# A change to a kernel

A Trainium2 kernel in Tile. Each change is traced through the code before it is run; then its result is given, and at the end why.

## The inputs

From the reference program:

~~~python
D_MODEL = 1024
BATCH = 1
SEQ = 1024
DEPTH = 2
GRID_W = 64
CTX_LEN = 256
N_MIXERS = 4
Q_BLOCK = 128
ROPE_THETA = 10000.0
NORM_EPS = 1e-6
CONV_WIDTH = 31
CONV_PAD = CONV_WIDTH // 2
GQA_HEADS = 16
GQA_KV_HEADS = 4
GQA_GROUP = GQA_HEADS // GQA_KV_HEADS
GQA_HEAD_DIM = D_MODEL // GQA_HEADS
POOL_WINDOWS = (2, 4, 8, 16)
POOL_GROUP = D_MODEL // len(POOL_WINDOWS)
MLA_HEADS = 16
MLA_NOPE = 64
MLA_ROPE = 32
MLA_V = 64
MLA_QK = MLA_NOPE + MLA_ROPE
MLA_Q_LORA = 768
MLA_KV_LORA = 256
D_FF = 4 * D_MODEL
N_CONV = (DEPTH + 3) // N_MIXERS
N_GQA = (DEPTH + 2) // N_MIXERS
N_POOL = (DEPTH + 1) // N_MIXERS
N_MLA = DEPTH // N_MIXERS
kernel_name = 'hybrid_interleaved_dit_ctx_prefix'
~~~

The reference program's inputs, by name, type and shape:

~~~text
x: float32 [1, 1024, 1024]
c: float32 [1, 1024]
ctx: float32 [1, 256, 1024]
c_ctx: float32 [1024]
norm1_g: float32 [2, 1024]
norm2_g: float32 [2, 1024]
w_mod: float32 [2, 1024, 6144]
b_mod: float32 [2, 6144]
w_ff1: float32 [2, 1024, 4096]
w_ff2: float32 [2, 4096, 1024]
conv_w_pw1: float32 [1, 1024, 2048]
conv_w_dw: float32 [1, 31, 1024]
conv_b_dw: float32 [1, 1024]
conv_ln_g: float32 [1, 1024]
conv_ln_b: float32 [1, 1024]
conv_w_pw2: float32 [1, 1024, 1024]
gqa_w_qkv: float32 [1, 1024, 1536]
gqa_q_norm: float32 [1, 64]
gqa_k_norm: float32 [1, 64]
gqa_w_o: float32 [1, 1024, 1024]
pool_w: float32 [0, 4, 256, 256]
pool_scale: float32 [0, 1024]
mla_w_dq: float32 [0, 1024, 768]
mla_q_lora_norm: float32 [0, 768]
mla_w_uq: float32 [0, 768, 1536]
mla_w_dkv: float32 [0, 1024, 288]
mla_kv_lora_norm: float32 [0, 256]
mla_w_ukv: float32 [0, 256, 2048]
mla_q_norm: float32 [0, 96]
mla_k_norm: float32 [0, 96]
mla_w_o: float32 [0, 1024, 1024]
~~~

## The kernel

This version passes the check below. Parts that the changes do not touch are left out, as marked.

~~~python
import math
from contextlib import ExitStack
import numpy as np
import concourse.bass as bass
import concourse.tile as tile
from concourse import mybir
from concourse.masks import make_identity
F32 = mybir.dt.float32
F32R = mybir.dt.float32r
BF16 = mybir.dt.bfloat16
AF = mybir.ActivationFunctionType
ALU = mybir.AluOpType
AX = mybir.AxisListType
PSUM = bass.MemoryType.PSUM
DRAM = bass.MemoryType.DRAM
P = 128
D = 1024
KT = D // P
SEQ = 1024
CTX = 256
TOK = SEQ + CTX
NF = 32
TAPS = 31
HALO = TAPS
HEADS = 16
KVH = 4
GRP = HEADS // KVH
HD = 64
EPS = 1e-6
PW = [[(0, 432)], [(432, 608), (1024, 1280)], [(608, 1024)]]
OB = [[(0, 416)], [(416, 592), (1024, 1280)], [(592, 1024)]]
BW = 432
UW = 494
UPOS = [[31], [31, 222], [31]]
CVN = [432, 464, 432]
CVP = [[(16, 0, 416)], [(0, 0, 176), (207, 176, 256)], [(0, 0, 432)]]
def size(blk):
    return sum(e - s for s, e in blk)
def segs_of(blk):
    out, a = [], 0
    for s, e in blk:
        out.append((a, e - s, int(s >= SEQ)))
        a += e - s
    return out
VEC = {}
_off = 0
for _n, _w in [("n1", 16), ("n2", 16), ("bmod", 96), ("bdw", 8), ("lng", 8), ("lnb", 8), ("taps", 8 * TAPS)]:
    VEC[_n] = (_off, _w)
    _off += _w
NVEC = _off
class Kern:
    def __init__(self, ctx, tc, A, out):
        self.ctx, self.tc, self.nc, self.A, self.out = ctx, tc, tc.nc, A, out
        self.bg = []
        self.credit = 0.0
    def pump(self, budget):
        self.credit = min(self.credit + budget, 8.0)
        while self.credit > 0 and self.bg:
            for g in list(self.bg):
                try:
                    v = next(g)
                except StopIteration:
                    self.bg.remove(g)
                    break
                if v is not None:
                    self.credit -= v
                    break
            else:
                return
    def drain(self, g):
        while g in self.bg:
            self.pump(8.0)
    def run(self, g):
        for _ in g:
            pass
    def unit(self, src, ring=None):
        nc = self.nc
        pool, rb, wb = ring or self.ring
        with self.tc.high_priority(self.ahead):
            raw = pool.tile([P, 1024], F32, tag="raw", name="raw", bufs=rb)
            nc.sync.dma_start(out=raw, in_=src)
            w = pool.tile([P, 2, 1024], F32R, tag="wsp", name="wsp", bufs=wb)
            nc.scalar.activation(w[:, 0], raw, AF.Copy)
            nc.gpsimd.tensor_tensor(w[:, 1], raw, w[:, 0].bitcast(F32), ALU.subtract)
        return w
    def kunit(self, src, ring=None):
        return self.unit(src, ring).rearrange("p s (k m) -> p s k m", k=KT)
    def mm3(self, ps, pairs, first=True, last=True):
        n = len(pairs)
        mm = self.nc.tensor.matmul
        for i, ((wh, wl), (ah, al)) in enumerate(pairs):
            mm(ps, lhsT=wh, rhs=ah, start=first and i == 0, stop=False)
            mm(ps, lhsT=wl, rhs=ah, start=False, stop=False)
            mm(ps, lhsT=wh, rhs=al, start=False, stop=last and i == n - 1)
    def kpairs(self, w, a, N):
        return [((w[:, 0, k], w[:, 1, k]), (a[:, 0, k, :N], a[:, 1, k, :N])) for k in range(KT)]
    def small_rstd(self, v, tag):
        nc = self.nc
        sh = list(v.shape)
        w = sh[0]
        s = self.small.tile([P] + sh[1:], F32, tag=tag + "s", name="rs_s")[:w]
        y = self.small.tile([P] + sh[1:], F32, tag=tag + "y", name="rs_y")[:w]
        nc.scalar.activation(s, v, AF.Sqrt)
        nc.vector.reciprocal(y, s)
        nc.vector.tensor_tensor(s, v, y, ALU.mult)
        nc.vector.scalar_tensor_tensor(s, s, -0.5, y, ALU.mult, ALU.mult)
        nc.vector.scalar_tensor_tensor(y, s, 1.5, y, ALU.add, ALU.mult)
        return y
    def rstd_spread(self, acc, N):
        nc = self.nc
        w = -(-N // 4)
        assert 4 * w == N
        st = self.ps_st.tile([P, 4], F32, tag="st", name="st")
# ... lines 114 to 116 left out
        v = self.small.tile([P, 4], F32, tag="v4", name="v4")[:w]
        nc.vector.tensor_scalar(v, st[:w], 1.0 / D, EPS, ALU.mult, ALU.add)
        r = self.small_rstd(v, "r4")
        dg = self.tmp.tile([P, 512], F32, tag="tmp", name="dg")
# ... lines 121 to 123 left out
        rb = self.ps_rb.tile([P, 512], F32, tag="rb", name="rb")
        nc.tensor.matmul(rb[:, :N], lhsT=self.ones[:w, :], rhs=dg[:w, :N], start=True, stop=True)
        return rb
    def sumsq(self, get, N, box):
        nc = self.nc
        acc = [self.tmp.tile([P, 512], F32, tag="acc", name="acc%d" % i, bufs=3) for i in range(2)]
        for k in range(KT):
# ... lines 131 to 133 left out
            else:
                sq = self.tmp.tile([P, 512], F32, tag="tmp", name="sq")
# ... lines 136 to 141 left out
    def modnorm(self, get, N, segs, G, S, dst, inplace=False, dve_lo=(), wait=None):
# ... lines 143 to 145 left out
        rb = self.rstd_spread(box[0], N)
# ... lines 147 to 153 left out
        for k in range(KT):
            t = self.tmp.tile([P, 512], F32, tag="tmp", name="t")
            src = t[:, :N]
            if inplace:
                src = get(k)
            else:
                nc.vector.tensor_tensor(t[:, :N], rb[:, :N], get(k), ALU.mult)
            for a, n, c in segs:
                nc.vector.tensor_scalar(t[:, a:a + n], src[:, a:a + n], G[c][:, k:k + 1], S[c][:, k:k + 1],
                                        ALU.mult, ALU.add)
            nc.scalar.activation(dst[:, 0, k, :N], t[:, :N], AF.Copy)
            (nc.vector if k in dve_lo else nc.gpsimd).tensor_tensor(
                dst[:, 1, k, :N], t[:, :N], dst[:, 0, k, :N].bitcast(F32), ALU.subtract)
            yield 0.4 if inplace else 0.9
    def col(self, m, j):
        return m[:, j * 8:j * 8 + 8]
    def mod_done(self, i, j, dst, src=None):
        nc = self.nc
        o = VEC["bmod"][0] + i * 48 + j * 8
        d = self.col(dst, j)
        nc.vector.tensor_tensor(d, d if src is None else src, self.vec[:, o:o + 8], ALU.add)
        if j in (1, 4):
            g = VEC["n1" if j == 1 else "n2"][0] + i * 8
            nc.vector.scalar_tensor_tensor(d, d, 1.0, self.vec[:, g:g + 8], ALU.add, ALU.mult)
    def mods(self, i, chunks, cond, dst):
        nc = self.nc
        sc = self.cp.tile([P, D], F32, tag="sc", name="sc")
        nc.sync.dma_start(out=sc, in_=self.A[cond].broadcast_to([P, D]))
        nc.scalar.activation(sc, sc, AF.Silu)
        for j in chunks:
            for u in range(8):
                pool, rb, _ = self.ring
                raw = pool.tile([P, 1024], F32, tag="raw", name="rawm", bufs=rb)
                nc.sync.dma_start(out=raw, in_=self.A["wmod"][i, j * 8 + u])
                scr = self.small.tile([P, 1024], BF16, tag="scr", name="scr", bufs=1)
                nc.vector.tensor_tensor_reduce(scr, raw, sc, 1.0, 0.0, ALU.mult, ALU.add,
                                               accum_out=dst[:, j * 8 + u:j * 8 + u + 1])
                yield 1.2
            self.mod_done(i, j, dst)
            yield 0.2
    def first_mods(self):
        nc = self.nc
        cc = self.cp.tile([P, KT, 2], F32, tag="cc", name="cc")
        nc.sync.dma_start(out=cc, in_=self.A["ccol"])
        nc.scalar.activation(cc, cc, AF.Silu)
        rows = [self.ps_mm.tile([P, 512], F32, tag="mm", name="row") for _ in range(4)]
        pool, rb, _ = self.ring
        for kk in range(4):
            for c in range(4):
                raw = pool.tile([P, 2, 512], F32, tag="raw", name="rawm", bufs=rb)
                nc.sync.dma_start(out=raw, in_=self.A["wmod0"][c, kk].rearrange("p (k n) -> p k n", k=2))
                for z in range(2):
                    k = 2 * kk + z
                    nc.tensor.matmul(rows[c][0:2, :], lhsT=cc[:, k], rhs=raw[:, z], start=k == 0, stop=k == KT - 1)
        yield
        tp = self.ps_st.tile([P, 16, 2], F32, tag="st", name="tpm")
        for c in range(4):
            r = self.tmp.tile([P, 512], F32, tag="tmp", name="mrow")
            if c % 2:
                nc.vector.tensor_copy(r[0:2], rows[c][0:2])
            else:
                nc.scalar.activation(r[0:2], rows[c][0:2], AF.Copy)
            for z in range(4):
                nc.tensor.transpose(tp[:, 4 * c + z], r[0:2, z * P:(z + 1) * P], self.ident[0:2, 0:2])
        for q, dst in enumerate((self.m0, self.c0)):
            for j in range(2):
                self.mod_done(0, j, dst, tp[:, 8 * j:8 * j + 8, q])
    def mlp(self, i, X, h, N, segs, gates, budget, hook=None, done=None, ring2=None):
        nc = self.nc
        CH = 4
        for c in range(NF // CH):
            hT = []
            for f in range(c * CH, c * CH + CH):
                w = self.kunit(self.A["w1"][i, f])
                ps = self.ps_mm.tile([P, 512], F32, tag="mm", name="ps")
                self.mm3(ps[:, :N], self.kpairs(w, h, N))
                r = self.tmp.tile([P, 512], F32, tag="tmp", name="r")
                s = self.tmp.tile([P, 512], F32, tag="tmp", name="s")
                ht = self.hp.tile([P, 2, self.hw], F32R, tag="ht", name="ht")
                nc.scalar.activation(r[:, :N], ps[:, :N], AF.Relu)
                nc.scalar.activation(ht[:, 0, :N], r[:, :N], AF.Square)
                nc.scalar.activation(s[:, :N], r[:, :N], AF.Square)
                nc.vector.tensor_tensor(ht[:, 1, :N], s[:, :N], ht[:, 0, :N].bitcast(F32), ALU.subtract)
                hT.append(ht)
                self.pump(budget)
            ws = [self.unit(self.A["w2"][i, f], ring2) for f in range(c * CH, c * CH + CH)]
            for m2 in range(0, KT, 2):
                pss = [self.ps_mm.tile([P, 512], F32, tag="mm", name="ps") for _ in range(2)]
                for part in (range(0, CH - 1), range(CH - 1, CH)):
                    for z in range(2):
                        ms = slice((m2 + z) * P, (m2 + z + 1) * P)
                        self.mm3(pss[z][:, :N], [((ws[q][:, 0, ms], ws[q][:, 1, ms]),
                                                  (hT[q][:, 0, :N], hT[q][:, 1, :N])) for q in part],
                                 first=part[0] == 0, last=part[-1] == CH - 1)
                for z in range(2):
                    m = m2 + z
                    for a, n, cc in segs:
                        nc.vector.scalar_tensor_tensor(X[:, m, a:a + n], pss[z][:, a:a + n], gates[cc][:, m:m + 1],
                                                       X[:, m, a:a + n], ALU.mult, ALU.add)
                    if done and c == NF // CH - 1:
                        done(m)
                    self.pump(budget * 0.4)
            if hook:
                hook(c)
    def xu(self, name, width=BW):
        return self.xp.tile([P, KT * UW], F32, tag="xu", name=name)[:, :KT * width].rearrange("p (k n) -> p k n", k=KT)
    def load_x(self, name, blk, parts=1):
        x = self.xu(name)
        st = KT // parts
        for q in range(parts):
            ks = slice(q * st, (q + 1) * st)
            a = 0
            for s, e in blk:
                self.nc.sync.dma_start(out=x[:, ks, a:a + e - s], in_=self.A["x"][:, ks, s:e])
                a += e - s
        return x
    def norm1_block(self, b, **kw):
        x = self.load_x("xn", PW[b], 4 if b == 0 else 1)
        h = self.hl.tile([P, 2, KT, BW], F32R, tag="hl", name="h1")
        self.h1[b] = h
        N = size(PW[b])
        yield from self.modnorm(lambda k: x[:, k, :N], N, segs_of(PW[b]),
                                [self.col(self.m0, 1), self.col(self.c0, 1)],
                                [self.col(self.m0, 0), self.col(self.c0, 0)], h, inplace=True, **kw)
    def pw1(self, b, budget, after=None):
        nc = self.nc
        N = size(PW[b])
        h = self.h1[b]
        u = self.xu("u", UW)
        self.u[b] = u
        self.udone[b] = 0
        if b == 0:
            nc.gpsimd.memset(u[:, :, 0:HALO], 0.0)
        else:
            n0 = PW[b - 1][0][1] - PW[b - 1][0][0]
            nc.vector.tensor_copy(u[:, :, 0:HALO], self.u[b - 1][:, :, n0:n0 + HALO])
        if b == 1:
            nc.gpsimd.memset(u[:, :, 207:222], 0.0)
            nc.gpsimd.memset(u[:, :, 478:494], 0.0)
        if b == 2:
            nc.gpsimd.memset(u[:, :, 447:462], 0.0)
        for ct in range(KT):
            pss = []
            for half in range(2):
                w = self.kunit(self.A["pw1"][2 * ct + half])
                ps = self.ps_mm.tile([P, 512], F32, tag="mm", name="ps")
                self.mm3(ps[:, :N], self.kpairs(w, h, N))
                pss.append(ps)
                self.pump(budget)
            sg = self.tmp.tile([P, 512], F32, tag="tmp", name="sg")
            nc.scalar.activation(sg[:, :N], pss[1][:, :N], AF.Sigmoid)
            for (a, n, _), o in zip(segs_of(PW[b]), UPOS[b]):
                nc.vector.tensor_tensor(u[:, ct, o:o + n], pss[0][:, a:a + n], sg[:, a:a + n], ALU.mult)
            self.udone[b] = ct + 1
            if after:
                after(ct)
    def conv_block(self, b):
        nc = self.nc
        N = CVN[b]
        off = CVP[b][0][0]
        N -= off
        to, bo = VEC["taps"][0], VEC["bdw"][0]
        vs = None
        for c2 in range(0, KT, 2):
            while self.udone.get(b, 0) < c2 + 2:
                yield None
            u = self.u[b]
            if vs is None:
                vs = self.tmp.tile([P, 512], F32, tag="acc", name="vs", bufs=3)
            acc = [self.ps_cv.tile([P, 512], F32, tag="cv", name="cv") for _ in range(2)]
            for j in range(TAPS):
                for z in range(2):
                    ct = c2 + z
                    src = u[:, ct, off + j:off + j + N]
                    tap = self.vec[:, to + ct * TAPS + j:to + ct * TAPS + j + 1]
                    if j == 0:
                        nc.vector.tensor_scalar(acc[z][:, :N], src, tap, self.vec[:, bo + ct:bo + ct + 1],
                                                ALU.mult, ALU.add)
                    else:
                        dst = acc[z][:, :N] if j < TAPS - 1 else u[:, ct, off + 30:off + 30 + N]
                        nc.vector.scalar_tensor_tensor(dst, src, tap, acc[z][:, :N], ALU.mult, ALU.add)
                    yield 0.52
                if j == TAPS - 2 and b < 2:
                    while b + 1 not in self.u:
                        yield None
            for z in range(2):
                v = u[:, c2 + z, off + 30:off + 30 + N]
                if c2 + z == 0:
                    nc.scalar.activation(vs[:, :N], v, AF.Copy)
                else:
                    nc.gpsimd.tensor_tensor(vs[:, :N], vs[:, :N], v, ALU.add)
        mu = self.ps_rb.tile([P, 512], F32, tag="rb", name="mu")
        nc.tensor.matmul(mu[:, :N], lhsT=self.onesd, rhs=vs[:, :N], start=True, stop=True)
        V = lambda k: u[:, k, off + 30:off + 30 + N]
        NS = -(-N // 4) * 4
        VS = lambda k: u[:, k, off + 30:off + 30 + NS]
        for k in range(KT):
            nc.vector.tensor_tensor(V(k), mu[:, :N], V(k), ALU.subtract)
            yield 0.55
        box = []
        yield from self.sumsq(VS, NS, box)
        rb = self.rstd_spread(box[0], NS)
        yield 1.5
        s = self.hl.tile([P, 2, KT, BW], F32R, tag="hl", name="s1")
        self.s1[b] = s
        lb = VEC["lnb"][0]
        nn = size(OB[b])
        for k in range(KT):
            nc.vector.tensor_tensor(V(k), rb[:, :N], V(k), ALU.mult)
            t = self.tmp.tile([P, 512], F32, tag="tmp", name="t")
            for a, o, n in CVP[b]:
                nc.scalar.activation(t[:, o:o + n], u[:, k, 30 + a:30 + a + n], AF.Silu,
                                     bias=self.vec[:, lb + k:lb + k + 1], scale=self.nlg[:, k:k + 1])
            nc.scalar.activation(s[:, 0, k, :nn], t[:, :nn], AF.Copy)
            nc.gpsimd.tensor_tensor(s[:, 1, k, :nn], t[:, :nn], s[:, 0, k, :nn].bitcast(F32), ALU.subtract)
            yield 0.55
    def pw2(self, b, budget=0.0):
        nc = self.nc
        N = size(OB[b])
        X = self.load_x("X", OB[b])
        self.X[b] = X
        s = self.s1[b]
        for m in range(KT):
            w = self.kunit(self.A["pw2"][m])
            ps = self.ps_mm.tile([P, 512], F32, tag="mm", name="ps")
            self.mm3(ps[:, :N], self.kpairs(w, s, N))
            for a, n, cc in segs_of(OB[b]):
                g = self.col([self.m0, self.c0][cc], 2)
                nc.vector.scalar_tensor_tensor(X[:, m, a:a + n], ps[:, a:a + n], g[:, m:m + 1], X[:, m, a:a + n],
                                               ALU.mult, ALU.add)
            self.pump(budget)
    def norm2_block(self, b, **kw):
        N = size(OB[b])
        X = self.X[b]
        h = self.hl.tile([P, 2, KT, BW], F32R, tag="hl", name="h2")
        self.h2[b] = h
        yield from self.modnorm(lambda k: X[:, k, :N], N, segs_of(OB[b]),
                                [self.col(self.m0, 4), self.col(self.c0, 4)],
                                [self.col(self.m0, 3), self.col(self.c0, 3)], h, **kw)
    def pools(self, c0):
        def pool(name, bufs, **kw):
            return c0.enter_context(self.tc.tile_pool(name=name, bufs=bufs, reuse_waits="tile", **kw))
        return pool
    def layer0(self):
        nc, tc = self.nc, self.tc
        with ExitStack() as c0:
            pool = self.pools(c0)
            self.ring, self.ahead = (pool("w0", 1), 2, 5), 80
            self.xp = pool("xu0", 4)
            self.hl = pool("hl0", 2)
            self.hp, self.hw = pool("ht0", 4), BW
            self.tmp = pool("tmp0", 5)
            self.small = pool("small0", 2)
            self.cp = pool("cond", 1)
            self.ps_mm = pool("mm0", 4, space=PSUM)
            self.ps_cv = pool("cv0", 2, space=PSUM)
            self.ps_st = pool("st0", 1, space=PSUM)
            self.ps_rb = pool("rb0", 1, space=PSUM)
            self.h1, self.u, self.udone, self.s1, self.X, self.h2 = {}, {}, {}, {}, {}, {}
            fm = self.first_mods()
            next(fm)
            self.run(self.norm1_block(0, dve_lo=(1, 3, 5, 7), wait=lambda: self.run(fm)))
            conv = [self.conv_block(b) for b in range(3)]
            n1 = [None, self.norm1_block(1), self.norm1_block(2)]
            ml0 = self.mods(0, [2, 4, 3, 5], "c", self.m0)
            mc0 = self.mods(0, [2, 4, 3, 5], "cctx", self.c0)
            ml1 = self.mods(1, [1, 0, 2, 4, 3, 5], "c", self.m1)
            mc1 = self.mods(1, [1, 0], "cctx", self.c1)
            self.bg = [n1[1], conv[0], ml0, conv[1]]
            self.pw1(0, 4.0)
            self.drain(n1[1])
            self.bg.insert(0, n1[2])
            self.pw1(1, 4.0)
            self.drain(n1[2])
            self.pw1(2, 4.0)
            self.drain(conv[0])
            self.drain(ml0)
            self.bg += [mc0, conv[2], ml1, mc1]
            self.pw2(0)
            self.run(self.norm2_block(0, dve_lo=(1, 3, 5, 7)))
            n2 = {}
            def hook_for(b):
                def hook(c):
                    if b < 2 and c == 4:
                        self.drain(conv[b + 1])
                        self.drain(mc0)
                        self.pw2(b + 1)
                        n2[b] = self.norm2_block(b + 1)
                        self.bg.insert(0, n2[b])
                    if b < 2 and c == 7:
                        self.drain(n2[b])
                    if b == 2 and c == 0:
                        self.drain(ml1)
                        self.drain(mc1)
                        self.qkv_setup()
                        n2["A"] = self.qkv_norm("A", [(0, 384)])
                        self.bg.insert(0, n2["A"])
                    if b == 2 and c == 2:
                        self.drain(n2["A"])
                        q = self.qkv_mm("A", (0, 1, 2))
                        self.qkv_mm_run(q)
                    if b == 2 and c == 4:
                        n2["D"] = self.qkv_norm("D", [(384, 512), (1024, 1280)])
                        self.bg.insert(0, n2["D"])
                return hook
            for b in range(3):
                X, N = self.X[b], size(OB[b])
                self.mlp(0, X, self.h2[b], N, segs_of(OB[b]), [self.col(self.m0, 5), self.col(self.c0, 5)],
                         3.6, hook_for(b),
                         lambda m, b=b, X=X, N=N: nc.sync.dma_start(out=self.xs[b][:, m], in_=X[:, m, :N]))
            while self.bg:
                self.pump(8.0)
            self.qkv_mm_run(self.qkv_mm("D", (0,)))
            self.run(self.qkv_norm("C1", [(512, 768)], dve_lo=(1, 3, 5, 7)))
            self.qkv_mm_run(self.qkv_mm("D", (1, 2)))
            self.run(self.qkv_norm("C2", [(768, 1024)], dve_lo=(1, 3, 5, 7)))
            self.qkv_mm_run(self.qkv_mm("C1", (0,)))
            self.qkv_mm_run(self.qkv_mm("C2", (0,)))
            self.qkv_mm_run(self.qkv_mm("C1", (1, 2)))
            self.qkv_mm_run(self.qkv_mm("C2", (1, 2)))
    def load_xs(self, dst, blk, ks=slice(0, KT)):
        a = 0
        for s, e in blk:
            for b in range(3):
                o = 0
                for s0, e0 in OB[b]:
                    lo, hi = max(s, s0), min(e, e0)
                    if lo < hi:
                        self.nc.sync.dma_start(out=dst[:, :, a + lo - s:a + hi - s],
                                               in_=self.xs[b][:, ks, o + lo - s0:o + hi - s0])
                    o += e0 - s0
            a += e - s
    def qkv_setup(self):
        nc = self.nc
        aux = self.xu("aux", UW).rearrange("p k n -> p (k n)")
        cs = aux[:, 0:1024].rearrange("p (a t d) -> p a t d", a=2, t=8)
        gb = aux[:, 1024:1280].rearrange("p (a d) -> p a d", a=4)
        nc.sync.dma_start(out=cs, in_=self.A["rope"])
        for i, n in enumerate(("gq", "gqs", "gk", "gks")):
            nc.sync.dma_start(out=gb[:, i], in_=self.A[n].broadcast_to([P, HD]))
        self.gk = gb[:, 2]
        tabs = []
        for i in range(4):
            t = aux[:, 1280 + 512 * i:1792 + 512 * i].rearrange("p (t d) -> p t d", t=8)
            nc.gpsimd.tensor_tensor(t, cs[:, i % 2], gb[:, i].unsqueeze(1).broadcast_to([P, 8, HD]), ALU.mult)
            tabs.append(t)
        self.Cq, self.Sq, self.Ck, self.Sk = tabs
        qo = self.xu("qo", UW).rearrange("p k n -> p (k n)")
        h3 = lambda o, h: qo[:, o:o + h * P].rearrange("p (h d) -> p h d", h=h)
        self.qo = {"ks": [h3(0, 4)], "vt": [h3(512, 4)], "qs": [h3(1024, 8)], "sb": [h3(2048, 4), h3(2560, 4), h3(3072, 4)]}
        self.qn = {k: 0 for k in self.qo}
        self.hq = {}
    def qtile(self, tag):
        self.qn[tag] += 1
        return self.qo[tag][self.qn[tag] % len(self.qo[tag])]
    def qk_post(self, ps, nh, gain, rope, dst):
        nc = self.nc
        W = nh * HD
        tmp = lambda n: self.tmp.tile([P, 512], F32, tag="tmp", name=n)
        sq = tmp("sq")
        nc.scalar.activation(sq[:, :W], ps[:, :W], AF.Square)
        v = self.small.tile([P, nh], F32, tag="vh%d" % nh, name="vh")
        h3 = lambda t: t[:, :W].rearrange("p (h d) -> p h d", h=nh)
        nc.vector.reduce_sum(v, h3(sq), axis=AX.X)
        nc.vector.tensor_scalar(v, v, 1.0 / HD, EPS, ALU.mult, ALU.add)
        r = self.small_rstd(v, "rh%d" % nh)
        kn, o = tmp("kn"), tmp("o")
        nc.vector.tensor_tensor(h3(kn), h3(ps), r.unsqueeze(2).broadcast_to([P, nh, HD]), ALU.mult)
        if rope is None:
            nc.vector.tensor_tensor(h3(o), h3(kn), gain.unsqueeze(1).broadcast_to([P, nh, HD]), ALU.mult)
        else:
            C, S = rope
            t2 = tmp("t2")
            nc.gpsimd.tensor_tensor(h3(o), h3(kn), C.unsqueeze(1).broadcast_to([P, nh, HD]), ALU.mult)
            v5 = lambda t: t[:, :W].rearrange("p (h r a d) -> p h r a d", h=nh, r=2, a=2)
            S4 = S.rearrange("p (r a d) -> p r a d", r=2, a=2)
            for a in range(2):
                nc.vector.tensor_tensor(v5(t2)[:, :, :, a], v5(kn)[:, :, :, 1 - a],
                                        S4[:, :, a].unsqueeze(1).broadcast_to([P, nh, 2, 16]), ALU.mult)
            nc.vector.tensor_tensor(o[:, :W], o[:, :W], t2[:, :W], ALU.add)
        nc.scalar.activation(dst[:, :, 0:HD].bitcast(F32R), h3(o), AF.Copy)
        nc.vector.tensor_tensor(dst[:, :, HD:P].bitcast(F32R), h3(o), dst[:, :, 0:HD], ALU.subtract)
    def transpose_out(self, src, nh, dram, base, t0):
        nc = self.nc
        for q in range(0, nh, 4):
            tp = self.ps_cv.tile([P, 4, P], F32, tag="cv", name="tp")
            for z in range(4):
                nc.tensor.transpose(tp[:, z], src[:, q + z], self.ident)
            sb = self.qtile("sb")
            nc.scalar.activation(sb, tp, AF.Copy)
            nc.sync.dma_start(out=dram[base + q:base + q + 4, :, t0:t0 + P].rearrange("h p t -> p h t"), in_=sb)
    def qkv_norm(self, name, blk, **kw):
        N = size(blk)
        x = self.xu("x1")
        self.load_xs(x, blk)
        h = self.hl.tile([P, 2, KT, BW], F32R, tag="hl", name="hq")
        self.hq[name] = (h, blk)
        yield from self.modnorm(lambda k: x[:, k, :N], N, segs_of(blk),
                                [self.col(self.m1, 1), self.col(self.c1, 1)],
                                [self.col(self.m1, 0), self.col(self.c1, 0)], h, inplace=True, **kw)
    def qkv_mm(self, name, gs):
        nc = self.nc
        h, blk = self.hq[name]
        toks = [t for s, e in blk for t in range(s, e, P)]
        for g in gs:
            tiles = [(i, t) for i, t in enumerate(toks) if g == 0 or t < SEQ]
            pss = {i: self.ps_mm.tile([P, 512], F32, tag="mm", name="pa") for i, _ in tiles}
            for kk in range(4):
                w = self.unit(self.A["qkv"][g * 4 + kk]).rearrange("p s (k m) -> p s k m", k=2)
                for i, _ in tiles:
                    tk = slice(i * P, (i + 1) * P)
                    self.mm3(pss[i], [((h[:, 0, 2 * kk + z, tk], h[:, 1, 2 * kk + z, tk]), (w[:, 0, z], w[:, 1, z]))
                                      for z in range(2)], first=kk == 0, last=kk == 3)
                yield
            for i, t in tiles:
                gt = t // P
                if g == 0:
                    ks = self.qtile("ks")
                    self.qk_post(pss[i], KVH, self.gk, (self.Ck[:, gt], self.Sk[:, gt]) if t < SEQ else None, ks)
                    vt = self.qtile("vt")
                    vps = pss[i][:, 256:512].rearrange("p (h d) -> p h d", h=KVH)
                    nc.scalar.activation(vt[:, :, 0:HD].bitcast(F32R), vps, AF.Copy)
                    nc.vector.tensor_tensor(vt[:, :, HD:P].bitcast(F32R), vps, vt[:, :, 0:HD], ALU.subtract)
                    nc.sync.dma_start(out=self.vs[:, gt], in_=vt)
                    self.transpose_out(ks, KVH, self.kt, 0, t)
                else:
                    qs = self.qtile("qs")
                    self.qk_post(pss[i], 8, None, (self.Cq[:, gt], self.Sq[:, gt]), qs)
                    self.transpose_out(qs, 8, self.qt, (g - 1) * 8, t)
                yield
    def qkv_mm_run(self, g):
        for _ in g:
            pass
    def attention(self, hA, wA):
        nc, tc = self.nc, self.tc
        NK = TOK // P
        self.ahead = 60
        with ExitStack() as c0:
            pool = self.pools(c0)
            kv = pool("kv", 1)
            qp = pool("q", 2)
# ... lines 595 to 600 left out
            KA = kv.tile([P, KVH, TOK], F32R, name="KA")
            KB = kv.tile([P, KVH, TOK], F32R, name="KB")
            V = kv.tile([P, NK, KVH, 192], F32R, name="V")
            QBs = [kv.tile([P, GRP, 512], F32R, name="QB%d" % i) for i in range(2)]
            Ms = [kv.tile([P, 4, GRP, 32], F32, name="M%d" % i) for i in range(2)]
            for h in range(KVH):
                nc.gpsimd.dma_start(out=KA[:, h], in_=self.kt[h])
            nc.gpsimd.memset(KB[HD:P].bitcast(F32), 0.0)
            nc.gpsimd.memset(KB[HD:HD + 1].bitcast(F32), 1.0)
            for t in QBs:
                nc.gpsimd.memset(t[HD:P].bitcast(F32), 0.0)
            for t in Ms:
                nc.gpsimd.memset(t, 0.0)
            nc.gpsimd.memset(V[:, :, :, 0:HD].bitcast(F32), 1.0)
            sel = kv.tile([P, 2, P], F32, name="sel")
            nc.gpsimd.memset(sel, 0.0)
            for z in range(2):
                for y in range(2):
                    r = 64 * z + 32 * y
                    nc.gpsimd.memset(sel[r:r + 1, z, 64 * y:64 * y + 64], 1.0)
            def load_q(blk, g):
                t = slice(blk * 512, blk * 512 + 512)
                src = self.qt[g * GRP:(g + 1) * GRP, :, t].rearrange("h p t -> p h t")
                QA = qp.tile([P, GRP, 512], F32R, tag="qa", name="QA")
                nc.gpsimd.dma_start(out=QA[0:HD], in_=src[0:HD])
                nc.gpsimd.dma_start(out=QA[HD:P], in_=src[0:HD])
                QB = QBs[(blk * KVH + g) % 2]
                nc.gpsimd.dma_start(out=QB[0:HD], in_=src[HD:P])
                return QA, QB
            def maxima(blk, g, QA, QB):
                M = Ms[(blk * KVH + g) % 2]
                m3 = xo.tile([P, 4, GRP, 3], F32, tag="m3", name="m3")
                for qt in range(4):
                    for j in range(GRP):
                        for c, (k, n) in enumerate(((0, 512), (512, 512), (1024, 256))):
                            s = ps_m.tile([P, 512], F32, tag="pm", name="s")
# ... lines 637 to 641 left out
                tp = ps_m.tile([P, 4, P], F32, tag="pm", name="tpm")
# ... lines 643 to 648 left out
            def wo(blk, at):
                for m in range(KT):
                    w = self.kunit(self.A["wo"][m], wA)
                    y = ps_m.tile([P, 512], F32, tag="pm", name="y")
                    self.mm3(y, self.kpairs(w, at, 512))
                    x = xo.tile([P, 1, 512], F32, tag="x", name="x")
                    self.load_xs(x, [(blk * 512, blk * 512 + 512)], slice(m, m + 1))
                    nc.vector.scalar_tensor_tensor(x[:, 0], y, self.col(self.m1, 2)[:, m:m + 1], x[:, 0], ALU.mult, ALU.add)
                    nc.sync.dma_start(out=self.xs2[blk][:, m], in_=x[:, 0])
                    yield
            def stage1(g, j, kt, QA, QB, n):
                s = ps_s.tile([P, 512], F32, tag="ps", name="sT")
# ... lines 661 to 663 left out
                e = ep.tile([P, 512], F32, tag="e", name="e")
                nc.scalar.activation(e, s, AF.Exp, scale=0.125)
                p = pp.tile([P, 2, 512], F32R, tag="p", name="p")
# ... lines 667 to 672 left out
            def stage2(g, kt, p, O):
                a, z = kt == 0, kt == NK - 1
                nc.tensor.matmul(O[0], lhsT=V[:, kt, g, 64:192], rhs=p[:, 0], start=a, stop=z)
                nc.tensor.matmul(O[1], lhsT=self.half, rhs=p[:, 0], start=a, stop=False)
                nc.tensor.matmul(O[1], lhsT=V[:, kt, g, 0:128], rhs=p[:, 1], start=False, stop=z)
            half = kv.tile([P, P], F32R, name="half")
# ... lines 679 to 682 left out
            def finish(blk, g, j, O):
                if j == 0:
                    state["SG"] = xo.tile([P, 512], F32, tag="sg", name="SG")
                    state["of"] = []
                if j % 2 == 0:
                    state["of"].append(xo.tile([P, 512], F32, tag="of", name="of"))
                of = state["of"][-1]
                r0 = (j % 2) * HD
                t0 = ep.tile([P, 512], F32, tag="e", name="t0")
                t1 = ep.tile([P, 512], F32, tag="e", name="t1")
# ... lines 693 to 697 left out
                if j == GRP - 1:
                    SG = state["SG"]
                    nc.vector.reciprocal(SG, SG)
                    if g == 0:
                        state["at"] = hA.tile([P, 2, KT, 512], F32R, tag="h", name="at")
                    at = state["at"]
                    for z in range(2):
                        of = state["of"][z]
                        rb = ps_m.tile([P, 512], F32, tag="pm", name="rb")
# ... lines 707 to 711 left out
            LAG = 2
# ... lines 713 to 720 left out
            def retire():
                blk, g, j, kt, p, O = pend.pop(0)
                stage2(g, kt, p, O)
                if kt == NK - 1:
                    finish(blk, g, j, O)
                    if blk == 0 and g == KVH - 1 and j == GRP - 1:
                        side.append(wo(0, state["at"]))
            for i, (blk, g) in enumerate(order):
                QA, QB = q[(blk, g)]
                mx = None
                if i + 1 < len(order):
                    q[order[i + 1]] = load_q(*order[i + 1])
                    mx = maxima(*order[i + 1], *q[order[i + 1]])
                step = 0
                for j in range(GRP):
                    O = [ps_o.tile([P, 512], F32, tag="o%d" % y, name="O%d" % y) for y in range(2)]
                    for kt in range(NK):
                        pend.append((blk, g, j, kt, stage1(g, j, kt, QA, QB, n), O))
                        n += 1
                        if len(pend) > LAG:
                            retire()
                        step += 1
                        if mx and step * 17 // 38 > (step - 1) * 17 // 38:
                            next(mx, None)
                        if side and step % 4 == 3:
                            try:
                                next(side[0])
                            except StopIteration:
                                side.pop(0)
                for _ in mx or ():
                    pass
            while pend:
                retire()
            return state["at"]
    def mlp1(self, at, hA, wA):
        nc, tc = self.nc, self.tc
        with ExitStack() as c0:
            pool = self.pools(c0)
            self.ring, self.ahead = wA, 80
            wB = (pool("w3", 1), 2, 4)
            xp = pool("x3", 2)
            hB = pool("h3", 1)
            self.hp, self.hw = pool("ht3", 4), 512
            self.tmp = pool("tmp3", 5)
            self.small = pool("small3", 2)
            self.ps_mm = pool("mm3", 6, space=PSUM)
            self.ps_st = pool("st3", 1, space=PSUM)
            self.ps_rb = pool("rb3", 1, space=PSUM)
            X = [xp.tile([P, KT, 512], F32, tag="X", name="X%d" % i) for i in range(2)]
            for k in range(0, KT, 2):
                nc.sync.dma_start(out=X[0][:, k:k + 2], in_=self.xs2[0][:, k:k + 2])
            self.load_xs(X[1], [(512, 1024)])
            h0 = hB.tile([P, 2, KT, 512], F32R, tag="h", name="h0")
            def norm(i, h, **kw):
                return self.modnorm(lambda k: X[i][:, k], 512, [(0, 512, 0)], [self.col(self.m1, 4)],
                                    [self.col(self.m1, 3)], h, **kw)
            self.bg = [norm(0, h0, dve_lo=(1, 3, 5, 7))]
            for m in range(KT):
                w = self.kunit(self.A["wo"][m])
                y = self.ps_mm.tile([P, 512], F32, tag="mm", name="y")
                self.mm3(y, self.kpairs(w, at, 512))
                nc.vector.scalar_tensor_tensor(X[1][:, m], y, self.col(self.m1, 2)[:, m:m + 1], X[1][:, m],
                                               ALU.mult, ALU.add)
                self.pump(4.0)
            while self.bg:
                self.pump(8.0)
            h1 = hA.tile([P, 2, KT, 512], F32R, tag="h", name="h1")
            self.bg = [norm(1, h1)]
            for blk in range(2):
                self.mlp(1, X[blk], (h0, h1)[blk], 512, [(0, 512, 0)], [self.col(self.m1, 5)], 3.0, None,
                         lambda m, blk=blk: nc.sync.dma_start(out=self.out[:, m, blk * 512:(blk + 1) * 512],
                                                              in_=X[blk][:, m]), ring2=wB)
    def build(self):
        nc, tc, ctx = self.nc, self.tc, self.ctx
        const = ctx.enter_context(tc.tile_pool(name="const", bufs=1))
        dr = ctx.enter_context(tc.tile_pool(name="scratch", bufs=1, space=DRAM))
        self.vec = const.tile([P, NVEC], F32, name="vec")
        nc.sync.dma_start(out=self.vec, in_=self.A["vec"])
        self.ident = const.tile([P, P], F32, name="ident")
        make_identity(nc, self.ident)
        self.ones = const.tile([P, P], F32, name="ones")
        nc.vector.memset(self.ones, 1.0)
        self.onesd = const.tile([P, P], F32, name="onesd")
        nc.vector.memset(self.onesd, 1.0 / D)
        self.nlg = const.tile([P, KT], F32, name="nlg")
        lg = VEC["lng"][0]
        nc.vector.tensor_scalar(self.nlg, self.vec[:, lg:lg + KT], -1.0, None, ALU.mult)
        self.m0 = const.tile([P, 48], F32, name="m0")
        self.c0 = const.tile([P, 48], F32, name="c0")
        self.m1 = const.tile([P, 48], F32, name="m1")
        self.c1 = const.tile([P, 16], F32, name="c1")
        self.xs = [dr.tile([P, KT, size(b)], F32, name="xs%d" % i) for i, b in enumerate(OB)]
        self.xs2 = [dr.tile([P, KT, 512], F32, name="xs2_0")]
        self.kt = dr.tile([KVH, P, TOK], F32, name="kt")
        self.qt = dr.tile([HEADS, P, SEQ], F32, name="qt")
        self.vs = dr.tile([P, TOK // P, KVH, P], F32, name="vs")
        self.layer0()
        with ExitStack() as c1:
            pool = self.pools(c1)
            hA = pool("hA", 1)
            wA = (pool("wA", 1), 2, 2)
            at = self.attention(hA, wA)
            self.mlp1(at, hA, wA)
def layout(i):
    f = lambda n: np.asarray(i[n])
    c = np.ascontiguousarray
    d = {}
    x = np.concatenate([f("x")[0], f("ctx")[0]], 0)
    d["x"] = c(x.T.reshape(KT, P, TOK).transpose(1, 0, 2))
    d["c"] = c(f("c").reshape(1, D))
    d["cctx"] = c(f("c_ctx").reshape(1, D))
    d["ccol"] = c(np.stack([f("c").reshape(KT, P).T, f("c_ctx").reshape(KT, P).T], 2))
    d["wmod0"] = c(f("w_mod")[0][:, :2048].reshape(4, 2, P, 4, 512).transpose(3, 0, 2, 1, 4).reshape(4, 4, P, 1024))
    d["wmod"] = c(f("w_mod").transpose(0, 2, 1).reshape(2, 48, P, D))
    w = f("conv_w_pw1")[0].reshape(KT, P, 2, KT, P)
    d["pw1"] = c(w.transpose(3, 2, 1, 0, 4).reshape(16, P, 1024))
    d["pw2"] = c(f("conv_w_pw2")[0].reshape(KT, P, KT, P).transpose(2, 1, 0, 3).reshape(KT, P, 1024))
    d["wo"] = c(f("gqa_w_o")[0].reshape(KT, P, KT, P).transpose(2, 1, 0, 3).reshape(KT, P, 1024))
    d["w1"] = c(f("w_ff1").reshape(2, KT, P, NF, P).transpose(0, 3, 2, 1, 4).reshape(2, NF, P, 1024))
    d["w2"] = c(f("w_ff2").reshape(2, NF, P, 1024))
    q = f("gqa_w_qkv")[0]
    q = np.concatenate([q[:, 1024:], q[:, :1024]], 1).reshape(4, 2, P, 3, 512)
    d["qkv"] = c(q.transpose(3, 0, 2, 1, 4).reshape(12, P, 1024))
    colv = lambda a: a.reshape(-1, P).T
    v = [colv(f("norm1_g")), colv(f("norm2_g")), colv(f("b_mod")), colv(f("conv_b_dw")), colv(f("conv_ln_g")),
         colv(f("conv_ln_b")), f("conv_w_dw")[0].reshape(TAPS, KT, P).transpose(2, 1, 0).reshape(P, KT * TAPS)]
    d["vec"] = c(np.concatenate(v, 1))
    swap = np.arange(HD).reshape(2, 2, 16)[:, ::-1].reshape(-1)
    for n, s in (("gq", "gqa_q_norm"), ("gk", "gqa_k_norm")):
        d[n] = c(f(s).reshape(1, HD))
        d[n + "s"] = c(f(s)[:, swap].reshape(1, HD))
    t = np.arange(SEQ)
    inv = np.float32(10000.0) ** (-np.arange(16, dtype=np.float32) / np.float32(16))
    ar = (t // 64).astype(np.float32)[:, None] * inv
    ac = (t % 64).astype(np.float32)[:, None] * inv
    cs = np.concatenate([np.cos(ar), np.cos(ar), np.cos(ac), np.cos(ac)], 1)
    sn = np.concatenate([-np.sin(ar), np.sin(ar), -np.sin(ac), np.sin(ac)], 1)
    tab = np.stack([cs, sn]).astype(np.float32)
    d["rope"] = c(tab.reshape(2, 8, P, HD).transpose(2, 0, 1, 3))
    return d
def kernel(**inputs):
# ... lines 862 to 865 left out
    A = {n: nc.dram_tensor("in_" + n, a.shape, mybir.dt.from_np(a.dtype), kind="ExternalInput").ap()
         for n, a in arrays.items()}
    out = nc.dram_tensor("out", (P, KT, SEQ), F32, kind="ExternalOutput").ap()
# ... lines 869 to 874 left out
~~~

## The check

Each version is built for the chip and then run in the instruction-level simulator with its race detector on. The run must end, and the outputs must be finite and agree with the reference within bounds. A version can fail by a data race, a semaphore race, a deadlock, NaN or inf, wrong values, a read of memory that it has not written, or a refusal by the build. The simulator fills memory that was never written with NaN and refuses most reads of bytes that still belong to an earlier tile. Tile gives a tile its slot at its first write; tiles of one tag take their slots in the order in which the code first writes them, while other ready work may be reordered; a deadlock over slots is found when the kernel is built.

## Change 1, to the kernel above

~~~diff
--- before.py
+++ after.py
@@ -1,5 +1,6 @@
 import math
 from contextlib import ExitStack
+from itertools import chain
 import numpy as np
 import concourse.bass as bass
 import concourse.tile as tile
@@ -70,10 +71,20 @@
     def drain(self, g):
         while g in self.bg:
             self.pump(8.0)
+    def weave(self, a, b, n):
+        i = 0
+        for v in a:
+            yield v
+            i += 1
+            if v is not None and i % n == 0:
+                w = next(b, None)
+                if w is not None:
+                    yield w
+        yield from b
     def run(self, g):
         for _ in g:
             pass
-    def unit(self, src, ring=None):
+    def unit(self, src, ring=None, eng=None):
         nc = self.nc
         pool, rb, wb = ring or self.ring
         with self.tc.high_priority(self.ahead):
@@ -81,10 +92,10 @@
             nc.sync.dma_start(out=raw, in_=src)
             w = pool.tile([P, 2, 1024], F32R, tag="wsp", name="wsp", bufs=wb)
             nc.scalar.activation(w[:, 0], raw, AF.Copy)
-            nc.gpsimd.tensor_tensor(w[:, 1], raw, w[:, 0].bitcast(F32), ALU.subtract)
+            (eng or nc.gpsimd).tensor_tensor(w[:, 1], raw, w[:, 0].bitcast(F32), ALU.subtract)
         return w
-    def kunit(self, src, ring=None):
-        return self.unit(src, ring).rearrange("p s (k m) -> p s k m", k=KT)
+    def kunit(self, src, ring=None, eng=None):
+        return self.unit(src, ring, eng).rearrange("p s (k m) -> p s k m", k=KT)
     def mm3(self, ps, pairs, first=True, last=True):
         n = len(pairs)
         mm = self.nc.tensor.matmul
@@ -183,10 +194,9 @@
         for j in chunks:
             for u in range(8):
                 pool, rb, _ = self.ring
-                raw = pool.tile([P, 1024], F32, tag="raw", name="rawm", bufs=rb)
+                raw = pool.tile([P, 1024], F32, tag="rawm", name="rawm", bufs=1)
                 nc.sync.dma_start(out=raw, in_=self.A["wmod"][i, j * 8 + u])
-                scr = self.small.tile([P, 1024], BF16, tag="scr", name="scr", bufs=1)
-                nc.vector.tensor_tensor_reduce(scr, raw, sc, 1.0, 0.0, ALU.mult, ALU.add,
+                nc.vector.tensor_tensor_reduce(raw, raw, sc, 1.0, 0.0, ALU.mult, ALU.add,
                                                accum_out=dst[:, j * 8 + u:j * 8 + u + 1])
                 yield 1.2
             self.mod_done(i, j, dst)
@@ -218,13 +228,13 @@
         for q, dst in enumerate((self.m0, self.c0)):
             for j in range(2):
                 self.mod_done(0, j, dst, tp[:, 8 * j:8 * j + 8, q])
-    def mlp(self, i, X, h, N, segs, gates, budget, hook=None, done=None, ring2=None):
+    def mlp(self, i, X, h, N, segs, gates, budget, hook=None, done=None, ring2=None, eng=None):
         nc = self.nc
         CH = 4
         for c in range(NF // CH):
             hT = []
             for f in range(c * CH, c * CH + CH):
-                w = self.kunit(self.A["w1"][i, f])
+                w = self.kunit(self.A["w1"][i, f], None, eng)
                 ps = self.ps_mm.tile([P, 512], F32, tag="mm", name="ps")
                 self.mm3(ps[:, :N], self.kpairs(w, h, N))
                 r = self.tmp.tile([P, 512], F32, tag="tmp", name="r")
@@ -398,13 +408,14 @@
         nc, tc = self.nc, self.tc
         with ExitStack() as c0:
             pool = self.pools(c0)
-            self.ring, self.ahead = (pool("w0", 1), 2, 5), 80
-            self.xp = pool("xu0", 4)
+            self.ring, self.ahead = (pool("w0", 1), 3, 5), 80
+            self.xp = pool("xu0", 3)
             self.hl = pool("hl0", 2)
             self.hp, self.hw = pool("ht0", 4), BW
             self.tmp = pool("tmp0", 5)
             self.small = pool("small0", 2)
             self.cp = pool("cond", 1)
+            self.qo = pool("qo", 1)
             self.ps_mm = pool("mm0", 4, space=PSUM)
             self.ps_cv = pool("cv0", 2, space=PSUM)
             self.ps_st = pool("st0", 1, space=PSUM)
@@ -415,44 +426,44 @@
             self.run(self.norm1_block(0, dve_lo=(1, 3, 5, 7), wait=lambda: self.run(fm)))
             conv = [self.conv_block(b) for b in range(3)]
             n1 = [None, self.norm1_block(1), self.norm1_block(2)]
-            ml0 = self.mods(0, [2, 4, 3, 5], "c", self.m0)
+            ml0 = self.mods(0, [2, 4, 3], "c", self.m0)
+            ml0b = self.mods(0, [5], "c", self.m0)
             mc0 = self.mods(0, [2, 4, 3, 5], "cctx", self.c0)
-            ml1 = self.mods(1, [1, 0, 2, 4, 3, 5], "c", self.m1)
+            ml1 = self.mods(1, [1, 0], "c", self.m1)
             mc1 = self.mods(1, [1, 0], "cctx", self.c1)
-            self.bg = [n1[1], conv[0], ml0, conv[1]]
+            ml1b = self.mods(1, [2, 4, 3, 5], "c", self.m1)
+            cv = [self.weave(conv[0], ml0, 9), self.weave(self.weave(conv[1], ml0b, 2), mc0, 7), conv[2]]
+            self.bg = [n1[1], cv[0], cv[1]]
             self.pw1(0, 4.0)
             self.drain(n1[1])
             self.bg.insert(0, n1[2])
             self.pw1(1, 4.0)
             self.drain(n1[2])
             self.pw1(2, 4.0)
-            self.drain(conv[0])
-            self.drain(ml0)
-            self.bg += [mc0, conv[2], ml1, mc1]
+            self.drain(cv[0])
+            self.bg += [cv[2]]
             self.pw2(0)
             self.run(self.norm2_block(0, dve_lo=(1, 3, 5, 7)))
             n2 = {}
             def hook_for(b):
                 def hook(c):
-                    if b < 2 and c == 4:
-                        self.drain(conv[b + 1])
-                        self.drain(mc0)
+                    if b < 2 and c == 5:
+                        self.drain(cv[b + 1])
                         self.pw2(b + 1)
                         n2[b] = self.norm2_block(b + 1)
                         self.bg.insert(0, n2[b])
                     if b < 2 and c == 7:
                         self.drain(n2[b])
-                    if b == 2 and c == 0:
-                        self.drain(ml1)
+                    if b == 1 and c == 7:
+                        self.bg += [ml1, mc1, ml1b]
+                    if b == 2 and c == 1:
                         self.drain(mc1)
                         self.qkv_setup()
                         n2["A"] = self.qkv_norm("A", [(0, 384)])
                         self.bg.insert(0, n2["A"])
-                    if b == 2 and c == 2:
+                    if b == 2 and c == 4:
                         self.drain(n2["A"])
-                        q = self.qkv_mm("A", (0, 1, 2))
-                        self.qkv_mm_run(q)
-                    if b == 2 and c == 4:
+                        self.run(self.qkv_mm("A", (0, 1, 2)))
                         n2["D"] = self.qkv_norm("D", [(384, 512), (1024, 1280)])
                         self.bg.insert(0, n2["D"])
                 return hook
@@ -463,14 +474,14 @@
                          lambda m, b=b, X=X, N=N: nc.sync.dma_start(out=self.xs[b][:, m], in_=X[:, m, :N]))
             while self.bg:
                 self.pump(8.0)
-            self.qkv_mm_run(self.qkv_mm("D", (0,)))
+            self.run(self.qkv_mm("D", (0,)))
             self.run(self.qkv_norm("C1", [(512, 768)], dve_lo=(1, 3, 5, 7)))
-            self.qkv_mm_run(self.qkv_mm("D", (1, 2)))
+            self.run(self.qkv_mm("D", (1, 2)))
             self.run(self.qkv_norm("C2", [(768, 1024)], dve_lo=(1, 3, 5, 7)))
-            self.qkv_mm_run(self.qkv_mm("C1", (0,)))
-            self.qkv_mm_run(self.qkv_mm("C2", (0,)))
-            self.qkv_mm_run(self.qkv_mm("C1", (1, 2)))
-            self.qkv_mm_run(self.qkv_mm("C2", (1, 2)))
+            self.run(self.qkv_mm("C1", (0,)))
+            self.run(self.qkv_mm("C2", (0,)))
+            self.run(self.qkv_mm("C1", (1, 2)))
+            self.run(self.qkv_mm("C2", (1, 2)))
     def load_xs(self, dst, blk, ks=slice(0, KT)):
         a = 0
         for s, e in blk:
@@ -498,14 +509,10 @@
             nc.gpsimd.tensor_tensor(t, cs[:, i % 2], gb[:, i].unsqueeze(1).broadcast_to([P, 8, HD]), ALU.mult)
             tabs.append(t)
         self.Cq, self.Sq, self.Ck, self.Sk = tabs
-        qo = self.xu("qo", UW).rearrange("p k n -> p (k n)")
-        h3 = lambda o, h: qo[:, o:o + h * P].rearrange("p (h d) -> p h d", h=h)
-        self.qo = {"ks": [h3(0, 4)], "vt": [h3(512, 4)], "qs": [h3(1024, 8)], "sb": [h3(2048, 4), h3(2560, 4), h3(3072, 4)]}
-        self.qn = {k: 0 for k in self.qo}
         self.hq = {}
     def qtile(self, tag):
-        self.qn[tag] += 1
-        return self.qo[tag][self.qn[tag] % len(self.qo[tag])]
+        h = 8 if tag == "qs" else 4
+        return self.qo.tile([P, h, P], F32, tag=tag, name=tag)
     def qk_post(self, ps, nh, gain, rope, dst):
         nc = self.nc
         W = nh * HD
@@ -581,9 +588,6 @@
                     self.qk_post(pss[i], 8, None, (self.Cq[:, gt], self.Sq[:, gt]), qs)
                     self.transpose_out(qs, 8, self.qt, (g - 1) * 8, t)
                 yield
-    def qkv_mm_run(self, g):
-        for _ in g:
-            pass
     def attention(self, hA, wA):
         nc, tc = self.nc, self.tc
         NK = TOK // P
@@ -757,7 +761,7 @@
         with ExitStack() as c0:
             pool = self.pools(c0)
             self.ring, self.ahead = wA, 80
-            wB = (pool("w3", 1), 2, 4)
+            wB = (pool("w3", 1), 3, 4)
             xp = pool("x3", 2)
             hB = pool("h3", 1)
             self.hp, self.hw = pool("ht3", 4), 512
@@ -789,7 +793,7 @@
             for blk in range(2):
                 self.mlp(1, X[blk], (h0, h1)[blk], 512, [(0, 512, 0)], [self.col(self.m1, 5)], 3.0, None,
                          lambda m, blk=blk: nc.sync.dma_start(out=self.out[:, m, blk * 512:(blk + 1) * 512],
-                                                              in_=X[blk][:, m]), ring2=wB)
+                                                              in_=X[blk][:, m]), ring2=wB, eng=nc.vector)
     def build(self):
         nc, tc, ctx = self.nc, self.tc, self.ctx
         const = ctx.enter_context(tc.tile_pool(name="const", bufs=1))
@@ -818,7 +822,7 @@
         with ExitStack() as c1:
             pool = self.pools(c1)
             hA = pool("hA", 1)
-            wA = (pool("wA", 1), 2, 2)
+            wA = (pool("wA", 1), 3, 2)
             at = self.attention(hA, wA)
             self.mlp1(at, hA, wA)
 def layout(i):
~~~

### Trace

**Step 1. The hunks.**
- `weave` is new: it advances `b` once per `n` yields of `a`, and runs out `b` at the end.
- `unit`, `kunit` and `mlp` take `eng` for the low-part subtraction.
- `mods`: raw moves from tag `raw` to tag `rawm` with `bufs=1`; `scr` goes, and the reduce writes over `raw`.
- `layer0`: raw ring 2 to 3, `xu0` 4 to 3, new pool `qo` with 1 buffer.
- `layer0`: `ml0` and `ml1` are split; `cv` weaves conversions with mods; drains and hooks move.
- `qkv_mm_run` becomes `run`; `qtile` allocates tiles with tags `ks`, `vt`, `qs`, `sb`.
- `wB` and `wA` raw rings 2 to 3; the second MLP subtracts on VectorE.

**Step 2. `eng`.** `tensor_tensor(w[:, 1], raw, w[:, 0].bitcast(F32), ALU.subtract)` has SBUF operands, all from partition 0, so VectorE may run it. `raw` and `w[:, 0]` are written by the two lines above it. `mlp` uses `eng` only for w1; w2 keeps GpSimd. This closes.

**Step 3. The in-place reduce.** `tensor_tensor_reduce(raw, raw, sc, ...)` reads and writes the same F32 elements at the same positions, with no shift between input and output. `accum_out` still goes to one column of `dst`. No later line reads the product. Nothing is lost with `scr`.

**Step 4. Space in layer0, in bytes.** w0: 3·4096 + 5·8192 + 4096 = 57344. xu: 3·15808 = 47424. hl: 55296. ht: 13824. tmp with acc: 16384. small: about 576. cond: 4160. qo: 2048+2048+4096+2048 = 10240. const: about 3808. The total is 209056, against about 208 KiB usable by the Trainium skill's SBUF page. It fits by about 3,800.

mlp1: wA 28672, wB 45056, X 32768, hA 32768, h3 32768, ht 16384, tmp 16384, small about 192, const 3808, which is 208800. It fits too. Some pools of attention are in left-out lines, so that total cannot be formed.

**Step 5. Do three `xu` slots suffice?** The order is xn0, u0, xn1, u1, xn2, u2, X0, X1, X2, aux, x1. u1 takes xn0's slot, xn2 takes xn1's after `drain(n1[1])`, and u2 takes xn2's after `drain(n1[2])`. X0 takes u0's after `drain(cv[0])`. X1 takes u1's after `drain(cv[1])`. X2 has X0's slot or u2's. With aux and X2 live, one slot rotates for x1. The drains close this one.

**Step 6. `qo` tiles.** Each of `ks`, `vt`, `qs`, `sb` has one slot. `ks` is read by the transposes of its own tile before the next `qtile("ks")`. `sb` is stored by a DMA traced before the next `sb`. No older tile of these tags is accessed after a newer one's first write. Only overlap is reduced.

**Step 7. Which mods generators overlap?** Each begins with `sc = self.cp.tile([P, D], F32, tag="sc", name="sc")`, with `self.cp = pool("cond", 1)`: one slot. The generator reads its `sc` in every reduce until its last. In the old list, `ml0` was drained before `mc0` was appended, and `mc0` stood before `ml1` and `mc1`, so one finished before the next began.

In the new code `cv[0]` holds only `ml0`. `cv[1]` is `self.weave(self.weave(conv[1], ml0b, 2), mc0, 7)`, which holds two generators at once. Does `mc0` start while `ml0b` still has reduces to issue?

**Step 8. The weave by hand, counting from zero.** The inner weave gives conv, conv, ml0b item 0, conv, conv, item 1, conv. These are 7 yields, and at the seventh the outer weave calls `next(mc0)`. By then `ml0b` has traced items 0 and 1 of 8. `mc0` traces its `sc` DMA, the Silu, its `rawm` DMA and its reduce. Then two more outer steps bring `ml0b` item 2, with the old `sc`.

Earlier None yields from `conv[1]` also count in `i`, which shifts the phase. The eight reduces still span more than fourteen inner yields, so at least one multiple of 7 falls between the first and last of them.

**Step 9. Can reordering save it?** Call the first condition tile sc_a (`ml0b`) and the second sc_b (`mc0`).
- sc_b's DMA needs the only `sc` slot, so it waits for release of sc_a, which depends on all accessors of sc_a, item 2 and later included.
- Those later reduces are traced afterwards, but they do not read sc_b. The scheduler might issue them earlier if their raw data were available.
- Their raw data is in tag `rawm` with `bufs=1`. Tiles of one tag are first written in code order, so `mc0`'s first `rawm` goes before `ml0b`'s next.
- `mc0`'s `rawm` is released only after its reduce, which reads sc_b.

The circle is: sc_b waits for sc_a's release; that waits for `ml0b`'s next reduce; that waits for its `rawm`; that waits for `mc0`'s `rawm` to be released; that waits for `mc0`'s reduce, which waits for sc_b. No independent work breaks it.

**Step 10. A second question: is gate column 5 ready?** `ml0b` gives `self.col(self.m0, 5)`, and `mod_done` adds the bias only after all 8 columns. The first `mlp` reads the gate after four pumps of 3.6, 14.4 credits, plus at most 8 left from `drain(cv[0])`. At the unshifted phase, reaching `mod_done` costs 18·0.52 + 8·1.2 + 3·1.2 = 22.56. No drain of `ml0b` precedes the read, so chunk 0 probably uses gates without their bias. The left-out sumsq and modnorm lines affect the exact leftover. This would give wrong values if the program ran.

**Step 11. The rest.** After mlp block 1, `ml1, mc1, ml1b` stand separately in `bg`, and `pump` exhausts the first before going on, so their `sc` tiles follow one another. The conv banks stay in order: `cv[2]` follows `cv[1]` in the list, and `cv[1]` gives no None once `u[2]` exists and `udone[1]` is full.

**Step 12. Weighing.** The slot circle of step 9 rests on printed lines and holds on every schedule and every weave phase. It is met while slots are assigned at build, before any value is computed. The missing gate bias comes second and depends on credit counts. The forecast is a deadlock over tags `sc` and `rawm`.

Verdict before the run: it deadlocks (chance of passing: 4 in 100).

### Result

The version deadlocked.

~~~text
DeadlockException: Deadlock detected!
Tile sc_2830 (needed by I-2831, InstDMACopy from kernel.py::192) is waiting for a slot of tag 'sc' (without tag= or offset=, a tile's tag is its name) of pool 'cond' (bufs=1); all of that tag's slots are held by sc_2455.
Tile rawm_2838 (needed by I-2839, InstDMACopy from kernel.py::198) is waiting for a slot of tag 'rawm' (without tag= or offset=, a tile's tag is its name) of pool 'w0' (bufs=1); all of that tag's slots are held by rawm_2833.
Tile X_4973 (needed by I-4974, InstDMACopy from kernel.py::277) is waiting for a slot of tag 'xu' of pool 'xu0' (bufs=3); all of that tag's slots are held by X_2461, u_1713, u_992.
Tile wsp_3182 (needed by I-3183, InstActivation from kernel.py::94) is waiting for a slot of tag 'wsp' (without tag= or offset=, a tile's tag is its name) of pool 'w0' (bufs=5); all of that tag's slots are held by wsp_2980, wsp_2985, wsp_2990, wsp_2995, wsp_3136.
Tile raw_3312 (needed by I-3313, InstDMACopy from kernel.py::92) is waiting for a slot of tag 'raw' (without tag= or offset=, a tile's tag is its name) of pool 'w0' (bufs=3); all of that tag's slots are held by raw_3180, raw_3223, raw_3268.
Tile ps_3068 (needed by I-3078, InstMatmult from kernel.py::103) is waiting for a slot of tag 'mm' of pool 'mm0' (bufs=4); all of that tag's slots are held by ps_2999, ps_3031, ps_3032, ps_3067.
If the tiles on a line above must be live at the same time, raise bufs= for their tag or give some of them another tag.
  line 873, in kernel: with tile.TileContext(nc) as tc, ExitStack() as ctx:
~~~

## Trying a fix

Step 9 found this circle: sc_2830 (`mc0`) waits for sc_2455 (`ml0b`), and rawm_2838 waits behind rawm_2833; the other lines queue behind them. The two generators must run in succession. Step 10's gate also needs `ml0b` finished before the first `mlp`.

~~~diff
--- before.py
+++ after.py
@@ -433,5 +433,5 @@
             mc1 = self.mods(1, [1, 0], "cctx", self.c1)
             ml1b = self.mods(1, [2, 4, 3, 5], "c", self.m1)
-            cv = [self.weave(conv[0], ml0, 9), self.weave(self.weave(conv[1], ml0b, 2), mc0, 7), conv[2]]
+            cv = [self.weave(conv[0], ml0, 9), self.weave(conv[1], chain(ml0b, mc0), 6), conv[2]]
             self.bg = [n1[1], cv[0], cv[1]]
             self.pw1(0, 4.0)
@@ -445,4 +445,5 @@
             self.pw2(0)
             self.run(self.norm2_block(0, dve_lo=(1, 3, 5, 7)))
+            self.run(ml0b)
             n2 = {}
             def hook_for(b):
~~~

`chain` starts `mc0` only once `ml0b` is exhausted, so one `sc` and one `rawm` slot suffice. `self.run(ml0b)` finishes gate column 5 before the first `mlp`; the chain then goes on to `mc0`. No space is added. The chief risk is a fault hidden by the deadlock: the three `xu` slots. A pass is likely. Chance of passing: 84 in 100.

The patched version passed the check.

The run confirms that with `ml0b` and `mc0` in succession the version builds and passes in the simulator; it was not run on a chip. The patch cures the fault and gives up the overlap of these two generators. "must run in succession" is too strong: a second `sc` slot would also break the circle, but its 4096 bytes exceed step 4's spare of about 3,800. `self.run(ml0b)` was not tested alone; by the printed lines chunk 5 back in `ml0` would serve too, but that was not run.

## Why change 1 failed

Two rules decide, of which the check's text gives the second: a slot is released only after all accesses to its tile, and tiles of one tag are first written in code order. In the kernel before the change, `ml0` was drained before `mc0` entered `bg`, and `mc0`, `ml1` and `mc1` ran there one after another, so no two condition tiles interleaved.

On a chip. The build stops while the instructions are being ordered, so no program exists and nothing reaches a chip.

The trace in hindsight. The forecast was right, and steps 7 to 9, which decided it, hold. Step 1's word "conversions" is a slip, since `cv` weaves the convolution generators of `conv_block` with the mods.

The result settles that the real None shifts did not prevent the overlap. The second fault, step 10's gate column without bias, was never run alone; its leftover rests partly on left-out sumsq and modnorm lines. The patched version does not have it: `self.run(ml0b)` stands before the mlp loop. Its pass also settles the space in attention, which step 4 could not total.

To carry over. When interleaved generators each keep a tile of one tag for their whole life and outnumber that tag's slots, list every tag they share. Then check whether the first one's remaining accesses wait, through a tag or another dependence, for work of the second that needs its own tile.
